# A change to a kernel

A Trainium2 kernel in raw Bass. Each change is traced through the code before it is run; then its result is given, and at the end why.

## The inputs

From the reference program:

~~~python
D_MODEL = 1024
BATCH = 1
SEQ = 128
DEPTH = 1
DEC_BATCH = 1
DEC_SEQ = 512
PAST_LEN = 128
GRID_W = 64
EPS = 1e-6
FOURIER_GROUPS = 8
FOURIER_GROUP_DIM = 128
FOURIER_DIM = FOURIER_GROUPS * FOURIER_GROUP_DIM
D_INNER = 2 * D_MODEL
HEAD_DIM = 64
N_HEADS = D_INNER // HEAD_DIM
N_GROUPS = 4
HEADS_PER_GROUP = N_HEADS // N_GROUPS
D_STATE = 128
GN = N_GROUPS * D_STATE
CONV_DIM = D_INNER + 2 * GN
CONV_W = 5
CHUNK = 128
COL_Z = FOURIER_DIM
COL_XBC = COL_Z + D_INNER
COL_DT = COL_XBC + CONV_DIM
COL_GATE = COL_DT + 2 * N_HEADS
D_IN_PROJ = COL_GATE + 2 * D_MODEL
PEER_HEADS = 8
N_KEYS = 128
N_EXPERTS = N_KEYS * N_KEYS
D_KEY = 256
HALF_KEY = D_KEY // 2
TOPK = 16
TOKEN_BLOCK = 128
kernel_name = 'hybrid_fnet_ssd_peer_diffusion_step'
_drawn_inputs = setup_inputs
def setup_inputs(seed: int = 0) -> dict:
    key = jax.random.key(seed)
    ks = jax.random.split(key, 32)
    f32 = jnp.float32
    nrm = lambda k, shape, s: jax.random.normal(k, shape, f32) * s
    dt0 = jnp.exp(jax.random.uniform(ks[14], (DEPTH, 2, N_HEADS), f32, np.log(1e-3), np.log(1e-1)))
    return {
        'x_prompt': nrm(ks[0], (BATCH, SEQ, D_MODEL), 1.0),
        'x_sample': nrm(ks[1], (DEC_BATCH, DEC_SEQ, D_MODEL), 1.0),
        'state_ssd': nrm(ks[2], (DEC_BATCH, DEPTH, 2, N_HEADS, HEAD_DIM, D_STATE), 0.1),
        'c': nrm(ks[3], (DEC_BATCH, D_MODEL), 1.0),
        'c_ctx': nrm(ks[4], (D_MODEL,), 1.0),
        'w_ada': nrm(ks[5], (DEPTH, D_MODEL, 6 * D_MODEL), 0.3 * D_MODEL ** -0.5),
        'b_ada': nrm(ks[6], (DEPTH, 6 * D_MODEL), 0.02),
        'norm_mix_pre': 1.0 + nrm(ks[7], (DEPTH, D_MODEL), 0.02),
        'norm_mix_post': 1.0 + nrm(ks[8], (DEPTH, D_MODEL), 0.02),
        'norm_ffn_pre': 1.0 + nrm(ks[9], (DEPTH, D_MODEL), 0.02),
        'norm_ffn_post': 1.0 + nrm(ks[10], (DEPTH, D_MODEL), 0.02),
        'w_in': nrm(ks[11], (DEPTH, D_MODEL, D_IN_PROJ), D_MODEL ** -0.5),
        'w_conv': nrm(ks[12], (DEPTH, CONV_W, CONV_DIM), CONV_W ** -0.5),
        'b_conv': nrm(ks[13], (DEPTH, CONV_DIM), 0.02),
        'a_log': jnp.log(jax.random.uniform(ks[15], (DEPTH, 2, N_HEADS), f32, 1.0, 16.0)),
        'dt_bias': dt0 + jnp.log(-jnp.expm1(-dt0)),
        'd_skip': 1.0 + nrm(ks[16], (DEPTH, 2, N_HEADS), 0.1),
        'ssd_norm': 1.0 + nrm(ks[17], (DEPTH, D_INNER), 0.02),
        'w_fourier': nrm(ks[18], (DEPTH, FOURIER_DIM, D_MODEL), FOURIER_DIM ** -0.5),
        'w_ssd_out': nrm(ks[19], (DEPTH, D_INNER, D_MODEL), D_INNER ** -0.5),
        'w_out': nrm(ks[20], (DEPTH, D_MODEL, D_MODEL), D_MODEL ** -0.5),
        'peer_query': nrm(ks[21], (DEPTH, D_MODEL, PEER_HEADS * D_KEY), D_MODEL ** -0.5),
        'peer_sub_keys': nrm(ks[22], (DEPTH, PEER_HEADS, 2, N_KEYS, HALF_KEY), HALF_KEY ** -0.5),
        'peer_u': nrm(ks[23], (DEPTH, N_EXPERTS, D_MODEL), D_MODEL ** -0.5),
        'peer_v': nrm(ks[24], (DEPTH, N_EXPERTS, D_MODEL), D_MODEL ** -0.5),
    }
def setup_inputs(seed=0):
    import zlib
    import numpy as np
    out = dict(_drawn_inputs(seed))
    spreads = {}
    factors = {'state_ssd': 3.555,
     'norm_mix_post': 4.766,
     'norm_ffn_post': 8.0,
     'd_skip': 2.868,
     'ssd_norm': 4.597}
    for name, (base, spread) in spreads.items():
        noise = np.random.default_rng([zlib.crc32(name.encode()), seed]).standard_normal(out[name].shape)
        drawn = base * np.exp(spread * noise) if base else spread * noise
        out[name] = __import__('jax').numpy.asarray(drawn.astype(out[name].dtype))
    for name, factor in factors.items():
        out[name] = (out[name] * factor).astype(out[name].dtype)
    return out
~~~

## The kernel

This version passes the check below. Parts that the changes do not touch are left out, as marked.

~~~python
from contextlib import ExitStack, contextmanager
import numpy as np
import concourse.bass as bass
from concourse import mybir
from concourse.bass import ds
F32 = mybir.dt.float32
BF16 = mybir.dt.bfloat16
U32 = mybir.dt.uint32
I32 = mybir.dt.int32
ACT = mybir.ActivationFunctionType
ALU = mybir.AluOpType
AX = mybir.AxisListType
P = 128
D = 1024
KT = D // P
NT = 5
LAT = (NT - 1) * P
TOK = NT * P
HEADS, HD, NG = 32, 64, 4
HG = HEADS // NG
GC = HG * HD
DI = HEADS * HD
TAPS = 5
COL_Z, COL_X = 1024, 3072
COL_B, COL_C = COL_X + DI, COL_X + DI + NG * P
COL_DT = COL_X + DI + 2 * NG * P
COL_GATE = COL_DT + 2 * HEADS
D_IN = COL_GATE + 2 * D
PH, TOPK, NKEY = 8, 16, 128
EPS = 1e-6
GELU_C, GELU_A = float(np.sqrt(2 / np.pi)), 0.044715
NEG = -1e30
LOWEST = -3.0e38
NSLOT = 8
NS = NT * PH
SH1, SC1, GA1, SH2, SC2, GA2 = range(6)
JOB_ADA, JOB_XBC, JOB_U, JOB_FO, JOB_GA, JOB_Z, JOB_GB, JOB_SO, JOB_WO, JOB_Q = (
    0, 12, 20, 22, 24, 26, 30, 32, 36, 38)
Q_U, Q_FO, Q_GA, Q_Z, Q_GB, Q_SO, Q_WO = 0, 10, 20, 30, 50, 60, 80
T_NORM1, T_XB, T_Y, T_MERGE, T_NORM2 = 0, 10, 38, 58, 68
XB_UNITS = 7
STATES = [(1, 4), (1, 3), (1, 2), (1, 0), (0, 0), (0, 1), (0, 2), (0, 3)]
def loaded(n):
    slot, turn = n % 2, n // 2
    extra = 0
    if slot == 1 and n >= JOB_XBC:
        extra = min((n - JOB_XBC) // 2 + 1, NG)
    return 16 * (turn + 1 + extra)
class Chain:
    def __init__(self, eng, sem):
        self.eng, self.sem, self.n, self.marks = eng, sem, 0, 0
    def __call__(self, ins, wait=None):
        ins.then_inc(self.sem, 1)
        self.n, self.marks = self.n + 1, self.marks + 1
        if wait:
            wait(self.eng, self.sem, self.n)
        else:
            self.eng.wait_ge(self.sem, self.n)
    @contextmanager
    def loop(self, count, steps):
        start, before = self.n, self.marks
        with self.eng.Fori(0, count) as i:
            self.n = i * steps + start
            yield i
            assert self.marks - before == steps, (self.marks - before, steps)
        self.n, self.marks = start + count * steps, before + count * steps
def layer_kernel(nc, a, outs):
    y_out, st_out = outs
    with ExitStack() as ctx:
        def sb(name, shape, dt=F32):
            return ctx.enter_context(nc.sbuf_tensor(name, shape, dt))
        def sem(name):
            return ctx.enter_context(nc.semaphore(name))
        bank = [ctx.enter_context(nc.psum_tensor(f"bank{i}", [P, 512], F32)) for i in range(8)]
# ... lines 75 to 86 left out
        convw = sb("convw_sb", [P, 24, TAPS])
        convb = sb("convb_sb", [P, 24])
# ... lines 89 to 95 left out
        KB = 256
        arena = sb("arena", [P, 189 * KB])
        def at(kb, n):
            o = int(kb * KB)
            assert o + n <= 189 * KB, (kb, n)
            return arena[:, o:o + n]
        hT = at(0, KT * TOK).rearrange("p (k t) -> p k t", k=KT)
        ring = [at(20 + 16 * s, 16 * KB) for s in range(2)]
        Y = at(52, NT * DI).rearrange("p (t c) -> p t c", t=NT)
        x0 = at(92, NT * D).rearrange("p (t c) -> p t c", t=NT)
        pos0 = at(112, 4 * D).rearrange("p (t c) -> p t c", t=4)
        xs = at(92, 4 * TOK).rearrange("p (i t) -> p i t", i=4)
        xtok = at(102, NT * GC).rearrange("p (t c) -> p t c", t=NT)
        Btok = at(112, TOK).rearrange("p (t c) -> p t c", t=NT)
        BT, CT = at(114.5, TOK), at(117, TOK)
        cin = at(119.5, 2 * 648).rearrange("p (s c) -> p s c", s=2)
        acc = at(124.625, 2 * 648).rearrange("p (s c) -> p s c", s=2)
        xd = at(129.75, 8 * 512).rearrange("p (s c) -> p s c", s=8)
        xc = at(145.75, 4 * 512).rearrange("p (s d c) -> p s d c", s=2, d=2)
        Ee = at(153.75, 2 * 512).rearrange("p (s j l) -> p s j l", s=2, j=4)
        Mm = at(157.75, 4 * 512).rearrange("p (s j l) -> p s j l", s=4, j=4)
        H = at(165.75, 8 * 512).rearrange("p (d s c) -> p d s c", d=2, s=4)
        cbT = at(181.75, TOK).rearrange("p (t c) -> p t c", t=NT)
        xD = at(184.25, 512)
        yt = xs.rearrange("p i t -> p (i t)")[:, 0:512]
        cst = xs.rearrange("p i t -> p (i t)")[:, 512:1536].rearrange("p (d c) -> p d c", d=2)
        Us = at(92, NT * D).rearrange("p (t c) -> p t c", t=NT)
        FT = at(112, KT * TOK).rearrange("p (k t) -> p k t", k=KT)
        Pq = at(132, 4 * TOK).rearrange("p (s d t) -> p s d t", s=2, d=2)
        posm = at(142, 2 * 4 * 512).rearrange("p (s k t) -> p s k t", s=2, k=4)
        a_out = at(158, NT * D).rearrange("p (t c) -> p t c", t=NT)
        gt = at(178, 4 * 512).rearrange("p (s c) -> p s c", s=4)
        chm = at(186.5, 3 * P).rearrange("p (i n) -> p i n", i=3)
# ... lines 129 to 161 left out
        S = {}
        def s(name):
            if name not in S:
                S[name] = sem(name)
            return S[name]
        NAMES = ("consts_in x_in pos_in w_free tm_full tm_free tr_full tr_free cond_ready ada_done coef_ready "
# ... lines 168 to 175 left out
        w_in = [sem("w_slot0_in"), sem("w_slot1_in")]
# ... lines 177 to 179 left out
        win = a["w_in"].rearrange("(k p) n -> p k n", p=P)
        CONSTS = ["shp", "cond", "ada_b", "norms", "ssd_norm", "conv_w", "conv_b", "a_log", "dt_bias", "d_skip"]
        def wait_alone(eng, semaphore, value):
            eng.wait_ge(semaphore, value)
            if not isinstance(value, int):
                eng.sem_inc(s("waited"), 1)
        @block.sync
        def _(sp):
            for nm in ("cst_out", "out_done"):
                sp.nop().then_inc(s(nm), 16)
            for dst, name in ((shp, "shp"), (cond, "cond"), (adab, "ada_b"), (norms, "norms"), (ssdn, "ssd_norm"),
                              (convw, "conv_w"), (convb, "conv_b")):
                sp.dma_start(dst[:], a[name]).then_inc(s("consts_in"), 16)
            for i, name in enumerate(("a_log", "dt_bias", "d_skip")):
                sp.dma_start(hrow[:, i, :], a[name].partition_broadcast(P)).then_inc(s("consts_in"), 16)
            def load(n, src, cols, first=False, k=KT, off=0):
                if not first:
                    wait_alone(sp, s("w_free"), n - 1)
                dst = ring[n % 2 if isinstance(n, int) else load.slot]
                dst = dst.rearrange("p (k c) -> p k c", k=k)[:, :, off:off + cols]
                sp.dma_start(dst, src).then_inc(w_in[n % 2 if isinstance(n, int) else load.slot], 16)
            wada = a["w_ada"].rearrange("(k p) n -> p k n", p=P)
            load(0, wada[:, :, 0:512], 512, True)
            load(1, wada[:, :, 512:1024], 512, True)
            sp.dma_start(x0[:, 0, :], a["x"][0:P, :]).then_inc(s("x_in"), 16)
            sp.dma_start(x0[:, 1:, :], a["x"][P:, :].rearrange("(t p) c -> p t c", p=P)).then_inc(s("x_in"), 16)
            sp.dma_start(pos0, a["pos"].rearrange("(t p) c -> p t c", p=P)).then_inc(s("pos_in"), 16)
            sp.dma_start(wdt[:], win[:, :, COL_DT:COL_DT + 64]).then_inc(s("wdt_in"), 16)
            sp.dma_start(chm, a["chm"]).then_inc(s("chm_in"), 16)
            with sp.Fori(1, 6) as i:
                for load.slot in range(2):
                    load(i * 2 + load.slot, wada[:, :, ds(i * 1024 + 512 * load.slot, 512)], 512)
            with sp.Fori(0, NG) as g:
                load.slot = 0
                load(g * 2 + JOB_XBC, win[:, :, ds(g * GC + COL_X, GC)], GC)
                load.slot = 1
                load(g * 2 + JOB_XBC + 1, win[:, :, ds(g * P + COL_B, P)], P)
                load(g * 2 + JOB_XBC + 1, win[:, :, ds(g * P + COL_C, P)], P, True, off=P)
                wait_alone(sp, s("y_full"), g * 10 + 1)
                wait_alone(sp, s("tr_free"), g * XB_UNITS + T_XB)
                sp.dma_start(H[:, 0, 0, :], a["state"][0, :, ds(g * GC, GC)]).then_inc(s("h0_in"), 16)
                sp.dma_start(H[:, 1, 3, :], a["state"][1, :, ds(g * GC, GC)]).then_inc(s("h0_in"), 16)
                wait_alone(sp, s("st_free"), g * 8 + 5)
                for d in range(2):
                    sp.dma_start(st_out[d, :, ds(g * GC, GC)], cst[:, d, :]).then_inc(s("cst_out"), 16)
            load(JOB_U, win[:, :, 0:512], 512)
            load(JOB_U + 1, win[:, :, 512:1024], 512)
            sp.wait_ge(s("y_free"), NG * NT + 1)
            for i, name in enumerate(("posc", "poss")):
                sp.dma_start(posm[:, i], a[name].rearrange("(k p) n -> p k n", p=P)).then_inc(s("posm_in"), 16)
            wf = a["w_fourier"].rearrange("(k p) n -> p k n", p=P)
            for j in range(2):
# ... lines 232 to 253 left out
            with sp.Fori(0, NT) as t:
                wait_alone(sp, s("out_ready"), t + 1)
                sp.dma_start(yv[:, ds(t, 1), :], pv.unsqueeze(1)).then_inc(s("out_done"), 16)
            sp.wait_ge(s("out_done"), 16 * NT + 16)
            sp.wait_ge(s("cst_out"), NG * 32 + 16)
        @block.tensor
        def _(pe):
            for nm in ("y_full", "v_used"):
                pe.nop().then_inc(s(nm), 1)
            mm = nc.tensor.matmul
            def need(n):
                pe.wait_ge(w_in[n % 2], loaded(n))
            pe.wait_ge(s("cond_ready"), 1)
            with pe.Fori(0, 6) as i:
                for slot in range(2):
                    pe.wait_ge(w_in[slot], i * 16 + 16)
                    w = ring[slot].rearrange("p (k c) -> p k c", k=KT)
                    for m in range(4):
                        for k in range(KT):
                            last = mm(bank[7][:, ds(i * 16 + (slot * 4 + m) * 2, 2)], w[:, k, m * P:(m + 1) * P],
                                      cond[:, k, :], start=(k == 0), stop=(k == KT - 1))
                    last.then_inc(s("w_free"), 1)
            def transpose_unit(u, blocks, bk=None):
                if not isinstance(u, int) or u >= 2:
                    pe.wait_ge(s("tr_free"), u - 1)
                b = bank[5 + (u % 2 if isinstance(u, int) else bk)]
                for i, blk in enumerate(blocks):
                    last = nc.tensor.transpose(b[:, i * P:(i + 1) * P], blk, ident)
                last.then_inc(s("tr_full"), 1)
            pe.wait_ge(s("consts_in"), 16 * len(CONSTS))
            for t in range(NT):
                pe.wait_ge(s("xn_ready"), t + 1)
                for h in range(2):
                    transpose_unit(T_NORM1 + 2 * t + h,
                                   [x0[:, t, (4 * h + i) * P:(4 * h + i + 1) * P] for i in range(4)])
            pe.wait_ge(s("tr_free"), T_XB)
            pe.wait_ge(s("wdt_in"), 16)
            pe.wait_ge(s("coef_ready"), 1)
# ... lines 292 to 298 left out
            for d in range(2):
                mm(b7[:, :, 32 * d:32 * d + 32], tri[d], dA[:, :, 32 * d:32 * d + 32], start=True, stop=True)
            mm(bank[0][:, 0:320], ones, dA.rearrange("p t h -> p (t h)"), start=True, stop=True).then_inc(s("cs_full"), 1)
            pe.wait_ge(s("tabs_ready"), 1)
            pe.wait_ge(s("identb_ready"), 1)
            with pe.Fori(0, NG) as g:
                if True:
                    pe.wait_ge(s("y_free"), g * NT + 1)
                for i in range(6):
                    if i == 0:
                        pe.wait_ge(w_in[0], g * 16 + loaded(JOB_XBC))
                    if i == 4:
                        pe.wait_ge(w_in[1], g * 32 + loaded(JOB_XBC + 1))
                    if i >= 2:
                        pe.wait_ge(s("ch_free"), g * 6 + i - 1)
                    w = ring[i // 4].rearrange("p (k c) -> p k c", k=KT)
                    c0 = (i % 4) * P
                    for k in range(KT):
                        mm(bank[i % 2][:, :], w[:, k, c0:c0 + P], hT[:, k, P:TOK], start=(k == 0), stop=(k == KT - 1))
                    for k in range(KT):
                        last = mm(bank[2 + i % 2][:, 0:P], w[:, k, c0:c0 + P], hT[:, k, 0:P],
                                  start=(k == 0), stop=(k == KT - 1))
                    last.then_inc(s("ch_full"), 1)
                    if i == 3 or i == 5:
                        pe.wait_ge(s("ch_full"), g * 6 + i + 1)
                        pe.nop().then_inc(s("w_free"), 1)
                pe.wait_ge(s("silu_done"), g * 6 + 6)
                for t in range(NT):
                    transpose_unit(g * XB_UNITS + T_XB + t, [xs[:, i, t * P:(t + 1) * P] for i in range(4)], t % 2)
# ... lines 328 to 332 left out
                last.then_inc(s("cb_full"), 1)
                pe.wait_ge(s("tr_free"), g * XB_UNITS + T_XB + 7)
                for k, (d, c) in enumerate(STATES):
                    pe.wait_ge(s("xd_ready"), g * 8 + k + 1)
                    if k >= 2:
                        pe.wait_ge(s("st_free"), g * 8 + k - 1)
                    mm(bank[k % 2][:, :], Btok[:, c, :], xd[:, k, :], start=True, stop=True).then_inc(s("st_full"), 1)
                def decay_rows(u):
                    c, hq = divmod(u, 2)
                    for d in range(2):
                        e = 2 * u + d
                        if e >= 4:
                            pe.wait_ge(s("e_done"), g * 20 + e - 3)
                        b = bank[2 * (u % 2) + d]
                        mm(b[:, :], identb[:], maskb[:, d, :].unsqueeze(1).broadcast_to([P, 4, P]),
                           start=True, stop=False, skip_group_check=True)
                        for j in range(4):
                            last = mm(b[:, j * P:(j + 1) * P],
                                      dAg[:, c, d, 4 * hq + j:4 * hq + j + 1].broadcast_to([P, P]), tri[d],
                                      start=False, stop=(j == 3), skip_group_check=True)
                        last.then_inc(s("e_full"), 1)
# ... lines 354 to 357 left out
                for u in range(2 * NT):
                    c, hq = divmod(u, 2)
                    if u + 1 < 2 * NT:
                        decay_rows(u + 1)
                    if c and not hq:
                        pe.wait_ge(s("cb_done"), g + 1)
                        pe.wait_ge(s("y_free"), g * NT + c + 1)
                        for d in range(2):
                            last = mm(bank[(4, 7)[d]][:, :], CT[:, c * P:(c + 1) * P], H[:, d, c - 1, :],
                                      start=True, stop=True)
                        last.then_inc(s("yo_full"), 1)
                    pe.wait_ge(s("m_done"), g * 20 + 2 * u + 2)
                    if not hq:
                        pe.wait_ge(s("xc_ready"), g * NT + c + 1)
                        if c >= 2:
                            pe.wait_ge(s("y_free"), g * NT + c)
                    for j in range(4):
                        r = 4 * hq + j
                        for d in range(2):
                            last = mm(bank[5 + c % 2][:, r * HD:(r + 1) * HD], Mm[:, 2 * (u % 2) + d, j, :],
                                      xc[:, c % 2, d, r * HD:(r + 1) * HD], start=(d == 0), stop=(d == 1))
                    last.then_inc(s("y_full"), 1)
            def product_tile(q, lhs, k_tiles, w, cols=512):
                t = q % NT
                if q >= NT:
                    pe.wait_ge(s("tm_free"), q - 4)
                for k in range(k_tiles):
                    last = mm(bank[t][:, 0:cols], lhs[:, k, t * P:(t + 1) * P], w[:, k, :],
                              start=(k == 0), stop=(k == k_tiles - 1))
                last.then_inc(s("tm_full"), 1)
            def job(n, q, lhs, k_tiles=KT, cols=512):
                need(n)
                w = ring[n % 2].rearrange("p (k c) -> p k c", k=k_tiles)
                for t in range(NT):
                    product_tile(q + t, lhs, k_tiles, w, cols)
                pe.wait_ge(s("tm_full"), q + NT)
                pe.nop().then_inc(s("w_free"), 1)
            pe.wait_ge(s("y_free"), NG * NT + 1)
            for j in range(2):
                job(JOB_U + j, Q_U + 5 * j, hT)
            pe.wait_ge(s("tm_free"), Q_U + 10)
            pe.wait_ge(s("posm_in"), 32)
            pe.wait_ge(s("chm_in"), 16)
            def over_positions(f):
                if f:
                    pe.wait_ge(s("d1_act"), f)
                    pe.wait_ge(s("d1_dve"), f)
                fs = slice(f * P, (f + 1) * P)
                for i in range(2):
                    for k in range(4):
                        mm(bank[5 + i][:, :], Us[:, 1 + k, fs], posm[:, i, k, :], start=(k == 0), stop=(k == 3))
                for i in range(2):
                    last = mm(bank[(7, 4)[i]][:, 0:P], Us[:, 0, fs], chm[:, i, :], start=True, stop=True)
                last.then_inc(s("d1_full"), 1)
            over_positions(0)
            for f in range(KT):
# ... lines 414 to 432 left out
            def turn_y(j):
                for t in range(NT):
                    pe.wait_ge(s("gt_used"), 10 + 5 * j + t + 1)
                    transpose_unit(T_Y + 5 * j + t, [Y[:, t, (4 * j + i) * P:(4 * j + i + 1) * P] for i in range(4)])
# ... lines 437 to 514 left out
        def _(act):
            act.nop().then_inc(s("pv_done"), 1)
            A = nc.scalar.activation
            ch = Chain(act, s("act"))
            act.wait_ge(s("consts_in"), 16 * len(CONSTS))
            A(cond[:], cond[:], ACT.Silu).then_inc(s("cond_ready"), 1)
            A(hrow[:, 0, :], hrow[:, 0, :], ACT.Exp).then_inc(s("nega"), 1)
            sq = hT.rearrange("p k t -> p (k t)")
            for t in range(NT):
                act.wait_ge(s("x_ready"), t) if t else act.wait_ge(s("x_in"), 32)
                A(sq[:, t * D:(t + 1) * D], x0[:, t, :], ACT.Square, accum_out=stat[:, t:t + 1]).then_inc(s("ssq1"), 1)
            act.wait_ge(s("var1"), 1)
# ... lines 527 to 532 left out
            act.wait_ge(s("tmc_ready"), 1)
            A(ecs, b7, ACT.Exp).then_inc(s("exps_ready"), 1)
            A(ecd, b0, ACT.Exp).then_inc(s("exps_ready"), 1)
            A(tmp, tmp, ACT.Exp).then_inc(s("exps_ready"), 1)
            with act.Fori(0, NG) as g:
                def silu(i):
                    act.wait_ge(s("conv_done"), g * 6 + i + 1)
                    if i == 0:
                        act.wait_ge(s("tr_full"), g * XB_UNITS + T_XB)
                        act.wait_ge(s("cst_out"), g * 32 + 16)
                        act.wait_ge(s("y_free"), g * NT + 1)
                    if i == 4:
                        act.wait_ge(s("y_full"), g * 10 + 1)
                    dst = xs[:, i, :] if i < 4 else (BT, CT)[i - 4]
                    A(dst[:, 0:P], acc[:, i % 2, 0:P], ACT.Silu)
                    A(dst[:, P:TOK], acc[:, i % 2, 132:644], ACT.Silu).then_inc(s("silu_done"), 1)
                for i in range(6):
                    act.wait_ge(s("ch_full"), g * 6 + i + 1)
                    if i >= 2:
                        act.wait_ge(s("conv_done"), g * 6 + i - 1)
                    A(cin[:, i % 2, 2:130], bank[2 + i % 2][:, 0:P], ACT.Copy)
                    A(cin[:, i % 2, 134:646], bank[i % 2][:, :], ACT.Copy).then_inc(s("ch_free"), 1)
                    if i:
                        silu(i - 1)
                silu(5)
                act.wait_ge(s("cb_full"), g + 1)
                A(cbT[:, 0:4, :], bank[4][:, :].rearrange("p (t c) -> p t c", t=4), ACT.Copy)
                A(cbT[:, 4, :], bank[7][:, 0:P], ACT.Copy).then_inc(s("cb_done"), 1)
                for e in range(20):
                    u, d = divmod(e, 2)
                    c, hq = divmod(u, 2)
                    act.wait_ge(s("e_full"), g * 20 + e + 1)
                    if e >= 2:
                        act.wait_ge(s("m_done"), g * 20 + e - 1)
                    for j in range(4):
                        last = A(Ee[:, e % 2, j, :], bank[2 * (u % 2) + d][:, j * P:(j + 1) * P], ACT.Exp,
                                 bias=ncs[:, c, ds(g * HG + 32 * d + 4 * hq + j, 1)])
                    last.then_inc(s("e_done"), 1)
            def take(q, dst, func, cols=512, **kw):
                act.wait_ge(s("tm_full"), q + 1)
                A(dst, bank[q % NT][:, 0:cols], func, **kw).then_inc(s("tm_free"), 1)
            for q in range(Q_U, Q_U + 10):
                j, t = divmod(q - Q_U, NT)
                take(q, Us[:, t, 512 * j:512 * j + 512], ACT.Copy)
            for f in range(KT):
                act.wait_ge(s("d1_full"), f + 1)
                if f >= 2:
                    act.wait_ge(s("d2_full"), f - 1)
                A(Pq[:, f % 2, 0, 0:P], bank[7][:, 0:P], ACT.Copy)
                A(Pq[:, f % 2, 0, P:TOK], bank[5][:, :], ACT.Copy).then_inc(s("d1_act"), 1)
            for q in range(Q_FO, Q_FO + 10):
                j, t = divmod(q - Q_FO, NT)
# ... lines 585 to 657 left out
        def _(pool):
            TT = nc.gpsimd.tensor_tensor
# ... lines 660 to 674 left out
            def rows_of(kind, m, step):
                slots, ins, used, table, idx = ((urow, u_in, "u_used", a["peer_u"], idx_u),
                                                (vrow, v_in, "v_used", a["peer_v"], idx_v))[kind]
                if isinstance(step, int) and step == 0 and m < NSLOT:
                    pass
                else:
                    wait_alone(pool, s(used), step * TOPK + (m - NSLOT + 2))
                nc.gpsimd.indirect_dma_start(
                    slots[:, m % NSLOT, :], None, table,
                    bass.IndirectOffsetOnAxis(ap=idx[rows_of.parity][:, m:m + 1], axis=0)).then_inc(ins[m % NSLOT], 16)
# ... lines 685 to 718 left out
        def _(dve):
            for nm in ("y_free", "u_used"):
                dve.nop().then_inc(s(nm), 1)
            V = nc.vector
            TT, TS, STT, CP = V.tensor_tensor, V.tensor_scalar, V.scalar_tensor_tensor, V.tensor_copy
            ch = Chain(dve, s("dve"))
            def rstd(cols, n, std_sem, var_sem):
                TS(cols, cols, 1.0 / n, EPS, ALU.mult, ALU.add).then_inc(s(var_sem), 1)
                dve.wait_ge(s(std_sem), 1)
# ... lines 728 to 769 left out
            ch(TT(v, b7, all5(hrow[:, 1, :]), ALU.add))
            STT(tmp, v, -1.0, v, ALU.mult, ALU.min).then_inc(s("v_ready"), 1)
            TS(dt_, v, 0.0, None, ALU.max)
            ch(TS(hrow[:, 0, :], hrow[:, 0, :], -1.0, None, ALU.mult))
            dve.wait_ge(s("softp"), 1)
            ch(TT(dt_, dt_, tmp, ALU.add))
            TT(dA, dt_, all5(hrow[:, 0, :]), ALU.mult).then_inc(s("dA_ready"), 1)
            dve.wait_ge(s("cs_full"), 1)
            ch(TS(ncs, b7, -1.0, None, ALU.mult))
            TT(tmp, b0, ncs, ALU.add).then_inc(s("tmc_ready"), 1)
            dve.wait_ge(s("exps_ready"), 3)
            TT(dtd, dt_, tmp, ALU.mult).then_inc(s("tabs_ready"), 1)
            for lo, hi in ((0, 2), (130, 134), (646, 648)):
                last = V.memset(cin[:, :, lo:hi], 0.0)
            ch(last)
            dve.wait_ge(s("tabs_ready"), 1)
            DVE_G = 6 * 4 + 6 + 4 * 3 + 1
            with ch.loop(NG, DVE_G) as g:
                for i in range(6):
                    tile = g * 4 + i if i < 4 else g + (16 if i == 4 else 20)
                    dve.wait_ge(s("ch_free"), g * 6 + i + 1)
                    if i >= 2:
                        dve.wait_ge(s("silu_done"), g * 6 + i - 1)
                    o = acc[:, i % 2, 0:644]
                    w = lambda k: convw[:, ds(tile, 1), k]
                    ch(TS(o, cin[:, i % 2, 0:644], w(0), convb[:, ds(tile, 1)], ALU.mult, ALU.add))
                    for k in range(1, TAPS):
                        last = STT(o, cin[:, i % 2, k:k + 644], w(k), o, ALU.mult, ALU.add)
                        if k < TAPS - 1:
                            ch(last)
                    last.then_inc(s("conv_done"), 1)
                CP(dAg[:, :, 0, :], dA[:, :, ds(g * HG, HG)])
                CP(dAg[:, :, 1, :], dA[:, :, ds(g * HG + 32, HG)]).then_inc(s("dAg_ready"), 1)
                for t in range(NT):
                    dve.wait_ge(s("tr_full"), g * XB_UNITS + T_XB + t + 1)
                    CP(xtok[:, t, :], bank[5 + t % 2][:, :]).then_inc(s("tr_free"), 1)
                dve.wait_ge(s("tr_full"), g * XB_UNITS + T_XB + 6)
                CP(Btok[:, 0:4, :], bank[6][:, :].rearrange("p (t c) -> p t c", t=4)).then_inc(s("tr_free"), 1)
                dve.wait_ge(s("tr_full"), g * XB_UNITS + T_XB + 7)
                CP(Btok[:, 4, :], bank[5][:, 0:P]).then_inc(s("tr_free"), 1)
                r8 = lambda ap: ap.rearrange("p (r w) -> p r w", r=HG)
                per_head = lambda table, c, d: table[:, c, ds(g * HG + 32 * d, HG)].unsqueeze(2).broadcast_to([P, HG, HD])
                dve.wait_ge(s("h0_in"), g * 32 + 32)
                dve.wait_ge(s("tr_free"), g * XB_UNITS + T_XB + 7)
                for k, (d, c) in enumerate(STATES):
                    if c:
# ... lines 816 to 819 left out
                        dve.wait_ge(s("st_full"), g * 8 + k + 1)
                        TT(there, there, bank[k % 2][:, :], ALU.add).then_inc(s("st_free"), 1)
                    else:
                        dve.wait_ge(s("st_full"), g * 8 + k + 1)
                        CP(cst[:, d, :], bank[k % 2][:, :]).then_inc(s("st_free"), 1)
                def scaled_x(c):
                    if c >= 2:
                        dve.wait_ge(s("y_full"), g * 10 + 2 * c - 1)
                    for d in range(2):
                        last = TT(r8(xc[:, c % 2, d, :]), r8(xtok[:, c, :]), per_head(dt_, c, d), ALU.mult)
                    last.then_inc(s("xc_ready"), 1)
                def chunk_out(c):
                    yc = Y[:, c, ds(g * GC, GC)]
                    dve.wait_ge(s("y_full"), g * 10 + 2 * c + 3)
                    dve.wait_ge(s("xD_ready"), g * NT + c + 1)
                    if c:
                        dve.wait_ge(s("yo_full"), g * 4 + c)
                        TT(r8(yc), r8(bank[4][:, :]), per_head(ecs, c, 0), ALU.mult)
                        ch(TT(r8(yt), r8(bank[7][:, :]), per_head(ecs, c, 1), ALU.mult))
                        ch(TT(yt, yt, xD, ALU.add))
                        ch(TT(yc, yc, yt, ALU.add))
                    else:
                        ch(CP(yc, xD))
                    TT(yc, yc, bank[5 + c % 2][:, :], ALU.add).then_inc(s("y_free"), 1)
                dve.wait_ge(s("cb_done"), g + 1)
                scaled_x(0)
                for u in range(2 * NT):
                    c, hq = divmod(u, 2)
                    for d in range(2):
                        e = 2 * u + d
                        dve.wait_ge(s("e_done"), g * 20 + e + 1)
                        if u >= 2:
                            dve.wait_ge(s("y_full"), g * 10 + u)
                        TT(Mm[:, 2 * (u % 2) + d], Ee[:, e % 2], cbT[:, c, :].unsqueeze(1).broadcast_to([P, 4, P]),
                           ALU.mult).then_inc(s("m_done"), 1)
                    if not hq:
                        if c:
                            chunk_out(c - 1)
                        if c + 1 < NT:
                            scaled_x(c + 1)
                chunk_out(NT - 1)
            for f in range(KT):
                dve.wait_ge(s("d1_full"), f + 1)
                if f >= 2:
                    dve.wait_ge(s("d2_full"), f - 1)
                CP(Pq[:, f % 2, 1, 0:P], bank[4][:, 0:P])
                CP(Pq[:, f % 2, 1, P:TOK], bank[6][:, :]).then_inc(s("d1_dve"), 1)
                if f:
                    dve.wait_ge(s("d2_full"), f)
                    CP(FT[:, f - 1, 0:P], bank[2 + (f - 1) % 2][:, 0:P])
                    CP(FT[:, f - 1, P:TOK], bank[(f - 1) % 2][:, :]).then_inc(s("d2_free"), 1)
            dve.wait_ge(s("d2_full"), KT)
            CP(FT[:, KT - 1, 0:P], bank[2 + (KT - 1) % 2][:, 0:P])
            CP(FT[:, KT - 1, P:TOK], bank[(KT - 1) % 2][:, :]).then_inc(s("d2_free"), 1)
            for n in range(10):
                j, t = divmod(n, NT)
                dve.wait_ge(s("tm_free"), Q_GA + n + 1)
                ao = a_out[:, t, 512 * j:512 * j + 512]
                TT(ao, ao, gt[:, n % 4, :], ALU.mult).then_inc(s("gt_used"), 1)
            def turned_y(j):
                for t in range(NT):
                    u = T_Y + 5 * j + t
                    dve.wait_ge(s("tr_full"), u + 1)
                    for i in range(4):
                        last = TS(yT[:, 4 * j + i, t * P:(t + 1) * P], bank[5 + u % 2][:, i * P:(i + 1) * P],
                                  ssdn[:, 4 * j + i:4 * j + i + 1], None, ALU.mult)
                    last.then_inc(s("tr_free"), 1)
# ... lines 887 to 942 left out
            def best16(vals, idx, src, src2):
                ch(V.max(vals[:, 0:8], src), wait_alone)
                V.max_index(idx[:, 0:8], vals[:, 0:8], src)
                ch(V.match_replace(src2, vals[:, 0:8], src, LOWEST), wait_alone)
                ch(V.max(vals[:, 8:16], src2), wait_alone)
                ch(V.max_index(idx[:, 8:16], vals[:, 8:16], src2), wait_alone)
# ... lines 949 to 971 left out
            TOP = 1 + 8 + 1 + 4 + 1 + 1 + 1 + 1 + 1
# ... lines 973 to 986 left out
            def tile_of(t):
                ch(CP(h2c, h2[:, ds(t, 1), :].rearrange("p t c -> p (t c)")))
            def result(t, who):
                dve.wait_ge(s("pv_done"), t + 2)
                ch(V.reciprocal(pstat[:, 2:3], pstat[:, 1:2]))
                ch(STT(pv, pv, pstat[:, 2:3], rows[:, 6 + who, :], ALU.mult, ALU.mult))
                TT(pv, pv, x1[:, ds(t, 1), :].rearrange("p t c -> p (t c)"), ALU.add).then_inc(s("out_ready"), 1)
# ... lines 994 to 1033 left out
    chm = np.stack([np.cos(ang), np.sin(ang), -np.sin(ang)], 1) / np.sqrt(P)
# ... lines 1035 to 1044 left out
    cols = lambda v, n: np.ascontiguousarray(np.asarray(v).reshape(n, P).T)
# ... lines 1046 to 1064 left out
def kernel(**inputs):
# ... lines 1066 to 1069 left out
    args = {k: nc.dram_tensor(f"in_{k}", v.shape, mybir.dt.from_np(v.dtype), kind="ExternalInput").ap()
            for k, v in arrays.items()}
    outs = (nc.dram_tensor("y_out", (TOK, D), F32, kind="ExternalOutput").ap(),
            nc.dram_tensor("state_out", (2, P, DI), F32, kind="ExternalOutput").ap())
# ... lines 1074 to 1079 left out
~~~

## The check

Each version is built for the chip and then run in the instruction-level simulator with its race detector on. The run must end, and the outputs must be finite and agree with the reference within bounds. A version can fail by a data race, a semaphore race, a deadlock, NaN or inf, wrong values, a read of memory that it has not written, or a refusal by the build. The simulator fills memory that was never written with NaN and refuses most reads of bytes that still belong to an earlier tile.

## Change 1, to the kernel above

~~~diff
--- before.py
+++ after.py
@@ -117,7 +117,7 @@
         H = at(165.75, 8 * 512).rearrange("p (d s c) -> p d s c", d=2, s=4)
         cbT = at(181.75, TOK).rearrange("p (t c) -> p t c", t=NT)
         xD = at(184.25, 512)
-        yt = xs.rearrange("p i t -> p (i t)")[:, 0:512]
+        yt = at(186.25, 512)
         cst = xs.rearrange("p i t -> p (i t)")[:, 512:1536].rearrange("p (d c) -> p d c", d=2)
         Us = at(92, NT * D).rearrange("p (t c) -> p t c", t=NT)
         FT = at(112, KT * TOK).rearrange("p (k t) -> p k t", k=KT)
@@ -205,26 +205,33 @@
             sp.dma_start(x0[:, 1:, :], a["x"][P:, :].rearrange("(t p) c -> p t c", p=P)).then_inc(s("x_in"), 16)
             sp.dma_start(pos0, a["pos"].rearrange("(t p) c -> p t c", p=P)).then_inc(s("pos_in"), 16)
             sp.dma_start(wdt[:], win[:, :, COL_DT:COL_DT + 64]).then_inc(s("wdt_in"), 16)
-            sp.dma_start(chm, a["chm"]).then_inc(s("chm_in"), 16)
             with sp.Fori(1, 6) as i:
                 for load.slot in range(2):
                     load(i * 2 + load.slot, wada[:, :, ds(i * 1024 + 512 * load.slot, 512)], 512)
-            with sp.Fori(0, NG) as g:
+            def load_group(g):
                 load.slot = 0
                 load(g * 2 + JOB_XBC, win[:, :, ds(g * GC + COL_X, GC)], GC)
                 load.slot = 1
                 load(g * 2 + JOB_XBC + 1, win[:, :, ds(g * P + COL_B, P)], P)
                 load(g * 2 + JOB_XBC + 1, win[:, :, ds(g * P + COL_C, P)], P, True, off=P)
+            def group_states(g, next_weights):
                 wait_alone(sp, s("y_full"), g * 10 + 1)
                 wait_alone(sp, s("tr_free"), g * XB_UNITS + T_XB)
                 sp.dma_start(H[:, 0, 0, :], a["state"][0, :, ds(g * GC, GC)]).then_inc(s("h0_in"), 16)
                 sp.dma_start(H[:, 1, 3, :], a["state"][1, :, ds(g * GC, GC)]).then_inc(s("h0_in"), 16)
+                next_weights()
                 wait_alone(sp, s("st_free"), g * 8 + 5)
                 for d in range(2):
                     sp.dma_start(st_out[d, :, ds(g * GC, GC)], cst[:, d, :]).then_inc(s("cst_out"), 16)
-            load(JOB_U, win[:, :, 0:512], 512)
-            load(JOB_U + 1, win[:, :, 512:1024], 512)
+            def load_u():
+                load(JOB_U, win[:, :, 0:512], 512)
+                load(JOB_U + 1, win[:, :, 512:1024], 512)
+            load_group(0)
+            with sp.Fori(0, NG - 1) as g:
+                group_states(g, lambda: load_group(g + 1))
+            group_states(NG - 1, load_u)
             sp.wait_ge(s("y_free"), NG * NT + 1)
+            sp.dma_start(chm, a["chm"]).then_inc(s("chm_in"), 16)
             for i, name in enumerate(("posc", "poss")):
                 sp.dma_start(posm[:, i], a[name].rearrange("(k p) n -> p k n", p=P)).then_inc(s("posm_in"), 16)
             wf = a["w_fourier"].rearrange("(k p) n -> p k n", p=P)
@@ -301,27 +308,26 @@
             mm(bank[0][:, 0:320], ones, dA.rearrange("p t h -> p (t h)"), start=True, stop=True).then_inc(s("cs_full"), 1)
             pe.wait_ge(s("tabs_ready"), 1)
             pe.wait_ge(s("identb_ready"), 1)
-            with pe.Fori(0, NG) as g:
-                if True:
-                    pe.wait_ge(s("y_free"), g * NT + 1)
-                for i in range(6):
-                    if i == 0:
-                        pe.wait_ge(w_in[0], g * 16 + loaded(JOB_XBC))
-                    if i == 4:
-                        pe.wait_ge(w_in[1], g * 32 + loaded(JOB_XBC + 1))
-                    if i >= 2:
-                        pe.wait_ge(s("ch_free"), g * 6 + i - 1)
-                    w = ring[i // 4].rearrange("p (k c) -> p k c", k=KT)
-                    c0 = (i % 4) * P
-                    for k in range(KT):
-                        mm(bank[i % 2][:, :], w[:, k, c0:c0 + P], hT[:, k, P:TOK], start=(k == 0), stop=(k == KT - 1))
-                    for k in range(KT):
-                        last = mm(bank[2 + i % 2][:, 0:P], w[:, k, c0:c0 + P], hT[:, k, 0:P],
-                                  start=(k == 0), stop=(k == KT - 1))
-                    last.then_inc(s("ch_full"), 1)
-                    if i == 3 or i == 5:
-                        pe.wait_ge(s("ch_full"), g * 6 + i + 1)
-                        pe.nop().then_inc(s("w_free"), 1)
+            def xbc_tile(g, i):
+                if i == 0:
+                    pe.wait_ge(w_in[0], g * 16 + loaded(JOB_XBC))
+                if i == 4:
+                    pe.wait_ge(w_in[1], g * 32 + loaded(JOB_XBC + 1))
+                if i or not isinstance(g, int):
+                    pe.wait_ge(s("ch_free"), g * 6 + i)
+                w = ring[i // 4].rearrange("p (k c) -> p k c", k=KT)
+                c0 = (i % 4) * P
+                for k in range(KT):
+                    mm(bank[2][:, :], w[:, k, c0:c0 + P], hT[:, k, P:TOK], start=(k == 0), stop=(k == KT - 1))
+                for k in range(KT):
+                    last = mm(bank[3][:, 0:P], w[:, k, c0:c0 + P], hT[:, k, 0:P],
+                              start=(k == 0), stop=(k == KT - 1))
+                last.then_inc(s("ch_full"), 1)
+                if i == 3 or i == 5:
+                    pe.wait_ge(s("ch_full"), g * 6 + i + 1)
+                    pe.nop().then_inc(s("w_free"), 1)
+            def scan_group(g, overlap):
+                pe.wait_ge(s("y_free"), g * NT + 1)
                 pe.wait_ge(s("silu_done"), g * 6 + 6)
                 for t in range(NT):
                     transpose_unit(g * XB_UNITS + T_XB + t, [xs[:, i, t * P:(t + 1) * P] for i in range(4)], t % 2)
@@ -341,9 +347,9 @@
                     c, hq = divmod(u, 2)
                     for d in range(2):
                         e = 2 * u + d
-                        if e >= 4:
-                            pe.wait_ge(s("e_done"), g * 20 + e - 3)
-                        b = bank[2 * (u % 2) + d]
+                        if e >= 2:
+                            pe.wait_ge(s("e_done"), g * 20 + e - 1)
+                        b = bank[d]
                         mm(b[:, :], identb[:], maskb[:, d, :].unsqueeze(1).broadcast_to([P, 4, P]),
                            start=True, stop=False, skip_group_check=True)
                         for j in range(4):
@@ -359,6 +365,8 @@
                     c, hq = divmod(u, 2)
                     if u + 1 < 2 * NT:
                         decay_rows(u + 1)
+                    if overlap and u < 6:
+                        xbc_tile(g + 1, u)
                     if c and not hq:
                         pe.wait_ge(s("cb_done"), g + 1)
                         pe.wait_ge(s("y_free"), g * NT + c + 1)
@@ -377,6 +385,11 @@
                             last = mm(bank[5 + c % 2][:, r * HD:(r + 1) * HD], Mm[:, 2 * (u % 2) + d, j, :],
                                       xc[:, c % 2, d, r * HD:(r + 1) * HD], start=(d == 0), stop=(d == 1))
                     last.then_inc(s("y_full"), 1)
+            for i in range(6):
+                xbc_tile(0, i)
+            with pe.Fori(0, NG - 1) as g:
+                scan_group(g, True)
+            scan_group(NG - 1, False)
             def product_tile(q, lhs, k_tiles, w, cols=512):
                 t = q % NT
                 if q >= NT:
@@ -534,27 +547,23 @@
             A(ecs, b7, ACT.Exp).then_inc(s("exps_ready"), 1)
             A(ecd, b0, ACT.Exp).then_inc(s("exps_ready"), 1)
             A(tmp, tmp, ACT.Exp).then_inc(s("exps_ready"), 1)
-            with act.Fori(0, NG) as g:
-                def silu(i):
-                    act.wait_ge(s("conv_done"), g * 6 + i + 1)
-                    if i == 0:
-                        act.wait_ge(s("tr_full"), g * XB_UNITS + T_XB)
-                        act.wait_ge(s("cst_out"), g * 32 + 16)
-                        act.wait_ge(s("y_free"), g * NT + 1)
-                    if i == 4:
-                        act.wait_ge(s("y_full"), g * 10 + 1)
-                    dst = xs[:, i, :] if i < 4 else (BT, CT)[i - 4]
-                    A(dst[:, 0:P], acc[:, i % 2, 0:P], ACT.Silu)
-                    A(dst[:, P:TOK], acc[:, i % 2, 132:644], ACT.Silu).then_inc(s("silu_done"), 1)
-                for i in range(6):
-                    act.wait_ge(s("ch_full"), g * 6 + i + 1)
-                    if i >= 2:
-                        act.wait_ge(s("conv_done"), g * 6 + i - 1)
-                    A(cin[:, i % 2, 2:130], bank[2 + i % 2][:, 0:P], ACT.Copy)
-                    A(cin[:, i % 2, 134:646], bank[i % 2][:, :], ACT.Copy).then_inc(s("ch_free"), 1)
-                    if i:
-                        silu(i - 1)
-                silu(5)
+            def into_cin(g, i):
+                act.wait_ge(s("ch_full"), g * 6 + i + 1)
+                if i >= 2:
+                    act.wait_ge(s("conv_done"), g * 6 + i - 1)
+                A(cin[:, i % 2, 2:130], bank[3][:, 0:P], ACT.Copy)
+                A(cin[:, i % 2, 134:646], bank[2][:, :], ACT.Copy).then_inc(s("ch_free"), 1)
+            def silu(g, i, first=False):
+                act.wait_ge(s("conv_done"), g * 6 + i + 1)
+                if i == 0 and not first:
+                    act.wait_ge(s("tr_full"), g * XB_UNITS + T_XB)
+                    act.wait_ge(s("cst_out"), g * 32 + 16)
+                if i == 5 and not first:
+                    act.wait_ge(s("yo_full"), g * 4)
+                dst = xs[:, i, :] if i < 4 else (BT, CT)[i - 4]
+                A(dst[:, 0:P], acc[:, i % 2, 0:P], ACT.Silu)
+                A(dst[:, P:TOK], acc[:, i % 2, 132:644], ACT.Silu).then_inc(s("silu_done"), 1)
+            def scan_exps(g, overlap):
                 act.wait_ge(s("cb_full"), g + 1)
                 A(cbT[:, 0:4, :], bank[4][:, :].rearrange("p (t c) -> p t c", t=4), ACT.Copy)
                 A(cbT[:, 4, :], bank[7][:, 0:P], ACT.Copy).then_inc(s("cb_done"), 1)
@@ -565,9 +574,24 @@
                     if e >= 2:
                         act.wait_ge(s("m_done"), g * 20 + e - 1)
                     for j in range(4):
-                        last = A(Ee[:, e % 2, j, :], bank[2 * (u % 2) + d][:, j * P:(j + 1) * P], ACT.Exp,
+                        last = A(Ee[:, e % 2, j, :], bank[d][:, j * P:(j + 1) * P], ACT.Exp,
                                  bias=ncs[:, c, ds(g * HG + 32 * d + 4 * hq + j, 1)])
                     last.then_inc(s("e_done"), 1)
+                    if overlap and d:
+                        if 1 <= u < 7:
+                            into_cin(g + 1, u - 1)
+                        if 3 <= u < 8:
+                            silu(g + 1, u - 3)
+                if overlap:
+                    silu(g + 1, 5)
+            for i in range(6):
+                into_cin(0, i)
+                if i:
+                    silu(0, i - 1, True)
+            silu(0, 5, True)
+            with act.Fori(0, NG - 1) as g:
+                scan_exps(g, True)
+            scan_exps(NG - 1, False)
             def take(q, dst, func, cols=512, **kw):
                 act.wait_ge(s("tm_full"), q + 1)
                 A(dst, bank[q % NT][:, 0:cols], func, **kw).then_inc(s("tm_free"), 1)
@@ -783,21 +807,20 @@
                 last = V.memset(cin[:, :, lo:hi], 0.0)
             ch(last)
             dve.wait_ge(s("tabs_ready"), 1)
-            DVE_G = 6 * 4 + 6 + 4 * 3 + 1
-            with ch.loop(NG, DVE_G) as g:
-                for i in range(6):
-                    tile = g * 4 + i if i < 4 else g + (16 if i == 4 else 20)
-                    dve.wait_ge(s("ch_free"), g * 6 + i + 1)
-                    if i >= 2:
-                        dve.wait_ge(s("silu_done"), g * 6 + i - 1)
-                    o = acc[:, i % 2, 0:644]
-                    w = lambda k: convw[:, ds(tile, 1), k]
-                    ch(TS(o, cin[:, i % 2, 0:644], w(0), convb[:, ds(tile, 1)], ALU.mult, ALU.add))
-                    for k in range(1, TAPS):
-                        last = STT(o, cin[:, i % 2, k:k + 644], w(k), o, ALU.mult, ALU.add)
-                        if k < TAPS - 1:
-                            ch(last)
-                    last.then_inc(s("conv_done"), 1)
+            def convolve(g, i):
+                tile = g * 4 + i if i < 4 else g + (16 if i == 4 else 20)
+                dve.wait_ge(s("ch_free"), g * 6 + i + 1)
+                if i >= 2:
+                    dve.wait_ge(s("silu_done"), g * 6 + i - 1)
+                o = acc[:, i % 2, 0:644]
+                w = lambda k: convw[:, ds(tile, 1), k]
+                ch(TS(o, cin[:, i % 2, 0:644], w(0), convb[:, ds(tile, 1)], ALU.mult, ALU.add))
+                for k in range(1, TAPS):
+                    last = STT(o, cin[:, i % 2, k:k + 644], w(k), o, ALU.mult, ALU.add)
+                    if k < TAPS - 1:
+                        ch(last)
+                last.then_inc(s("conv_done"), 1)
+            def scan_group(g, overlap):
                 CP(dAg[:, :, 0, :], dA[:, :, ds(g * HG, HG)])
                 CP(dAg[:, :, 1, :], dA[:, :, ds(g * HG + 32, HG)]).then_inc(s("dAg_ready"), 1)
                 for t in range(NT):
@@ -857,7 +880,14 @@
                             chunk_out(c - 1)
                         if c + 1 < NT:
                             scaled_x(c + 1)
+                    if overlap and 1 <= u < 7:
+                        convolve(g + 1, u - 1)
                 chunk_out(NT - 1)
+            for i in range(6):
+                convolve(0, i)
+            with ch.loop(NG - 1, 6 * 4 + 6 + 4 * 3 + 1) as g:
+                scan_group(g, True)
+            scan_group(NG - 1, False)
             for f in range(KT):
                 dve.wait_ge(s("d1_full"), f + 1)
                 if f >= 2:
~~~

### Trace

1. Hunks in order.
 - `yt` moves from `xs` to `at(186.25, 512)`.
 - sync: the `chm` load moves behind `y_free`; the group loop splits into `load_group`, `group_states`, `load_u`; group 3 is peeled with the Python int 3.
 - tensor: `xbc_tile` uses only banks 2 and 3; `scan_group` is looped for groups 0 to 2 and called with int 3.
 - `decay_rows` uses banks 0 and 1 with a wait on `e-1`.
 - `xbc_tile(g + 1, u)` is placed inside the scan.
 - scalar: `into_cin`, `silu`, `scan_exps`; the waits of `silu` change.
 - vector: `convolve(g + 1, u - 1)` inside the scan, loop count 3, last group peeled.

2. `yt` covers 186.25 to 188.25, `xD` 184.25 to 186.25, `chm` 186.5 to 188. Does the `chm` load overwrite a live `yt`? The load follows `sp.wait_ge(s("y_free"), NG * NT + 1)`, the last `chunk_out`, and PE still waits `chm_in` 16 before reading it. Lines 129 to 161 are left out, so other arena tenants there cannot be checked.

3. Weight counts. `loaded(12)` = 112, so group 1 waits for 128 on slot 0: six ada loads plus two, correct. `loaded(13)` = 128, plus 32 per group: six loads plus two per group, correct. `load_u`: 176 on slot 0 (6+4+1 loads), 240 on slot 1 (6+8+1), correct. Group 1's load of job 14 waits `w_free` 13, given at tile 3 of group 0; job 15 waits 14, given at tile 5. These do not depend on the scan, so SP reaches its `st_free` wait.

4. Banks 2 and 3. Tile i waits `ch_free` at `g * 6 + i`, the copy of the previous tile; for group 1 tile 0 that is 6. States use 0 and 1, `yo` 4 and 7, `y` and transposes 5 and 6. The pair 2, 3 is private to these tiles. Job U later writes banks 2 and 3 after PE has waited `silu_done` 24, which follows every copy.

5. Banks 0 and 1 in `decay_rows`: e=2 waits `e_done` at `g*20+1`, the reading of e=0 in the same bank. At e=19 the next writer is the next group's states; PE has by then waited `m_done` at `g*20+20`, which follows both exponentials.

6. Does the interleaving hang? At u=0 PE issues decay 1 and tile 0; ACT at u=1 does e=2, e=3, then `into_cin(g+1,0)`; DVE at u=1 makes `m_done` 3 and 4, then convolves 0. Middle: ACT at u=3 copies tile 2, which needs `conv_done` of tile 0 (DVE u=1), then `silu` 0; DVE at u=3 convolves 2, needing `silu_done` 1. Last: PE tile 5 at u=5 needs `into_cin` 4, done at ACT u=5 after e=11, whose rows PE issued before; DVE at u=6 convolves 5, needing `silu` 3, done at ACT u=6. No cycle appears. The chain count per trip is 24+6+12+1 = 43, as stated.

7. Removed waits in `silu`. The `y_full` wait before `BT`: `tr_full` at `(g+1)*7+10` covers the transposes of group g, and ACT has already waited `cb_full` at `g+1`. `CT` is read by `yo` until c=4, and tile 5 waits `yo_full` at `(g+1)*4`. The `y_free` wait protected `yt` in `xs`, and `yt` has left. With `first=True`, `x0` under `xs` is covered because PE waits `tr_free` at `T_XB` before its first tile. `cst` is protected by `cst_out` at `(g+1)*32+16`.

8. Slot reuse of `cin` and `acc` for i below 2. ACT has passed `conv_done` at `g*6+6` in `silu(g, 5)` before it refills `cin`. DVE refills `acc` after `tr_full`, which PE gives after `silu_done` at `g*6+6`. Both reuses are ordered.

9. The peeled group: does any helper behave differently when g is an int? `load_group(0)` uses `n % 2`, which is 0 and 1, as wanted. `xbc_tile(0, 0)` skips `ch_free`, nothing being before it. `transpose_unit` branches too: `b = bank[5 + (u % 2 if isinstance(u, int) else bk)]`. In the loop u is an expression, so `bk = t % 2` picks bank 5 for t=0, matching the vector side's `bank[5 + t % 2]`. In `scan_group(NG - 1, False)`, u = 3*7+10+t = 31+t is an int. For t=0, u=31 is odd, so bank 6 is taken and the passed `t % 2` is ignored; t=1, u=32, takes bank 5; t=2, u=33, bank 6.

10. The vector side for g=3: t=0 waits `tr_full` 32, which unit 31 gives, then copies bank 5. Unit 31 wrote bank 6. So `xtok[:, 0, :]` takes bank 5 and not the transpose. Is that read ordered against unit 32, which writes bank 5? Unit 32 waits `tr_free` at u-1 = 31, meaning units 0 to 30 are released; that is already true at the end of group 2's copies. The read of bank 5 gives the 32nd `tr_free`, for which only unit 33 waits. The write by PE and the read by DVE therefore run with nothing between them. The Trainium skill's PSUM page says that TensorE writing and VectorE reading the same bank and quadrant at once is a collision error, and that the hardware does not arbitrate.

11. Repeat at t=1: DVE after `tr_full` 33 copies bank 6, while unit 33 writes bank 6 once `tr_free` is 32, which the t=0 copy supplies; again unordered. Groups 0 to 2 keep the right pairing. Bank 5 holds earlier written data, so this is no read of unwritten memory, and the semaphores still count up, so nothing hangs here.

12. Weighing. The overlap, the weight counts and the moved buffers hold. The peeled last group flips the transposes' bank parity against the vector copies. The unordered access to bank 5 between unit 32 and the copy for t=0 exists on every schedule and is met first; wrong `xtok` values for group 3 would follow from the same fault. The forecast is a data race on PSUM.

Verdict before the run: it fails with a data race (chance of passing: 3 in 100).

### Result

The version failed with a data race.

~~~text
PsumBankConflict: PSUM bank conflict (core 0): DVE READ(bank5) and the earlier PE WRITE(bank5) both use PSUM bank 5, partitions 0-31, and nothing orders them: the earlier instruction is PE instruction #1537 and engine DVE is only synchronized with PE instructions through #1533.
Prior Instruction I-1127 :  PE Matmult out=[dt.float32@bank5_set+384:[[512, 128], [1, 128]]] in=[dt.float32@shape_consts_set:[[896, 128], [1, 128]], dt.float32@arena_set+25600:[[48384, 128], [1, 128]]] start_tensor_calc=True stop_tensor_calc=True is_transpose=True tile_size=(128, 128) tile_position=(0, 0)  update:S[tr_full]++1
Current Instruction I-7280 : DVE TensorCopy wait:S[tr_full]>=32 out=[dt.float32@arena_set+26112:[[48384, 128], [1, 512]]] in=[dt.float32@bank5_set:[[512, 128], [1, 512]]]  update:S[tr_free]++1
~~~

## Trying a fix

Steps 9 and 10 found it: `transpose_unit` ignores `bk` for the peeled group, so unit 31 goes to bank 6 and unit 32 to bank 5, unordered with I-7280, the copy waiting `tr_full` 32. A second edit orders the last `cst` stores before `Us`, which the peel and `load_u` uncovered.

~~~diff
--- before.py
+++ after.py
@@ -284,5 +284,5 @@
                 if not isinstance(u, int) or u >= 2:
                     pe.wait_ge(s("tr_free"), u - 1)
-                b = bank[5 + (u % 2 if isinstance(u, int) else bk)]
+                b = bank[5 + (u % 2 if bk is None else bk)]
                 for i, blk in enumerate(blocks):
                     last = nc.tensor.transpose(b[:, i * P:(i + 1) * P], blk, ident)
@@ -596,4 +596,5 @@
                 act.wait_ge(s("tm_full"), q + 1)
                 A(dst, bank[q % NT][:, 0:cols], func, **kw).then_inc(s("tm_free"), 1)
+            act.wait_ge(s("cst_out"), NG * 32 + 16)
             for q in range(Q_U, Q_U + 10):
                 j, t = divmod(q - Q_U, NT)
~~~

An explicit `bk` now wins, so group 3 pairs banks as groups 0 to 2 do; calls without it keep their parity. The change issues `load_u` before group 3's `cst` stores, so `w_in` no longer orders those reads before ACT writes `Us` over 94 to 98; the wait for 144 does. Those stores need only `st_free` 29, so no cycle arises. What remains is an unseen tenant or the code after group 3, which the failed run never showed. Chance of passing: 86 in 100.

The patched version passed the check.

The run confirms that the overlapped loops pass once the last group's transposes use the given bank; it was not run on a chip. The patch cures the message's fault and keeps the overlap. The calls for the group's last two transposes, units 36 and 37, stand in left-out lines, so that they pass a `bk` which matches the copies from bank 6 and bank 5 rests on the passing run. The `cst_out` wait was not tested alone, so its need rests on the code. The forecast says "Those stores need only `st_free` 29"; SP also waits first for `y_full` 31, `tr_free` 31, and `w_free` 19 and 20 in `load_u`.

## Why change 1 failed

The deciding rule is in the code: a PSUM bank picked by the writer must match the bank that the reader copies, because `tr_full` and `tr_free` count units and say nothing of banks. Before the change g came from `Fori` for all NG groups, so `u` was an expression and `bk` was used. A chip would be harmed: group 3 would also take the wrong transposes whatever the timing (not run).

The trace in hindsight. Step 9 decided it and step 10 named the exact pair, which the message confirms. Recounted: units 31 to 37 for group 3, 31 `tr_free` after group 2, weight counts 112, 128, 176 and 240, chain 43 per trip. The passing run bears out the counts and the overlap of steps 3 to 8 and the place of `yt` in step 2. The race of step 11, on bank 6, was never reported by itself; the same line removes it. Step 7 follows `cst_out` up to the last `silu`, and does not ask what guards the last group's stores, which now come after `load_u`, against the writes of `Us`.

To carry over. When a loop trip is peeled so that an index turns from a loop expression into a Python int, re-run every helper that branches on `isinstance(..., int)`, and compare the PSUM bank or buffer slot it picks with the one that the engine on the other side uses.
